# A change to a kernel

A Trainium2 kernel in raw Bass. Each change is traced through the code before it is run; then its result is given, and at the end why.

## The inputs

From the reference program:

~~~python
D_MODEL = 1024
BATCH = 1
SEQ = 256
DEPTH = 2
D_FF = 2816
FFN_HALF = 0.5
DN_HEAD_DIM = 128
DN_HEADS = D_MODEL // 128
DN_WIDTH = DN_HEADS * DN_HEAD_DIM
DN_CONV = 4
DN_CHUNK = 64
SB_HEAD_DIM = 128
SB_HEADS = D_MODEL // 128
SB_WIDTH = SB_HEADS * SB_HEAD_DIM
SB_BLOCK = 128
IN_SIZES = (3 * DN_WIDTH, DN_WIDTH, DN_HEADS, DN_HEADS, SB_WIDTH, SB_WIDTH, SB_WIDTH, D_MODEL, D_MODEL)
N_IN = 4 * DN_WIDTH + 2 * DN_HEADS + 3 * SB_WIDTH + 2 * D_MODEL
RMS_EPS = 1e-6
L2_EPS = 1e-6
GRID_W = 64
Q_BLOCK = 128
ROPE_THETA = 10000.0
EPS = 1e-6
MLA_HEADS = 6
MLA_NOPE = 64
MLA_ROPE = 32
MLA_V = 64
MLA_Q_RANK = 256
MLA_KV_RANK = 128
GQA_HEADS = 6
GQA_KV_HEADS = 2
GQA_DIM = 64
GMLP_GROUPS = 4
GMLP_DIM = 64
GMLP_CHUNK = 128
W_A = MLA_HEADS * MLA_V
W_B = GQA_HEADS * GQA_DIM
W_C = GMLP_GROUPS * GMLP_DIM
D_MIX = W_A + W_B + W_C
IN_SPLITS = (MLA_Q_RANK, MLA_KV_RANK, MLA_ROPE, W_B, GQA_KV_HEADS * GQA_DIM, GQA_KV_HEADS * GQA_DIM, 2 * W_C)
D_IN = 1568
MEM_HEADS = 4
def setup_inputs(seed=0):
    out = dict(first_inputs(seed))
    for name, value in second_inputs(seed + 1).items():
        if name != "x":
            out[name + "_2"] = value
    return out
def setup_inputs(seed=0):
    import zlib
    import numpy as np
    out = dict(_drawn_inputs(seed))
    spreads = {}
    factors = {'mla_q_norm_2': 3.368,
     'gqa_q_norm_2': 4.169,
     'gqa_k_norm_2': 4.681,
     'gmlp_v_norm_2': 3.744,
     'gmlp_b_s_2': 4.189,
     'mem_x_norm_2': 8.0,
     'mem_kv_norm_2': 8.0,
     'ffn_conv_b_2': 8.0}
    for name, (base, spread) in spreads.items():
        noise = np.random.default_rng([zlib.crc32(name.encode()), seed]).standard_normal(out[name].shape)
        drawn = base * np.exp(spread * noise) if base else spread * noise
        out[name] = __import__('jax').numpy.asarray(drawn.astype(out[name].dtype))
    for name, factor in factors.items():
        out[name] = (out[name] * factor).astype(out[name].dtype)
    return out
~~~

## The kernel

This version passes the check below. Parts that the changes do not touch are left out, as marked.

~~~python
from contextlib import ExitStack
from itertools import chain
import numpy as np
import concourse.bass as bass
from concourse import mybir
F32 = mybir.dt.float32
F32R = mybir.dt.float32r
ALU = mybir.AluOpType
ACT = mybir.ActivationFunctionType
AX_X = mybir.AxisListType.X
P = 128
D = 1024
S = 256
ST = S // P
KB = D // P
DFF = 2816
FB = DFF // P
NCH = FB // 2
DEPTH = 2
RING = 3
UNIT = 2048
EPS = 1e-6
HEADS = 8
CHUNK = 64
NPAIR = HEADS // 2
# ... lines 26 to 30 left out
FFN_UNITS = 3 * NCH
V1_FFN1, V1_MIX, V1_FFN2, V1_CONV, V1_ON, V1_SBQ, V1_SBK = 0, 8, 16, 24, 120, 121, 122
# ... lines 33 to 36 left out
LAYER2_TURNS = (MIX2_UNITS + FFN_UNITS) // RING
# ... lines 38 to 67 left out
    before = (j < i).astype(np.float32)
# ... lines 69 to 99 left out
    def link(self, ins):
        self.n += 1
        ins.then_inc(self.sem, 1)
        self.eng.wait_ge(self.sem, self.n)
# ... lines 104 to 106 left out
PRE_ACT = Steps(["sq", "rs"])
# ... lines 108 to 123 left out
M2_ACT = Steps(["sq", "gv", "rs", "wst", "gelu", "vrs", "qa", "kv", "e0"]
               + sum([[f"pt{b}"] + ([f"e{b + 1}"] if b + 1 < M2_BATCHES else []) + (["seg2", "seg0"] if b == M2_SEG_AFTER else [])
                      for b in range(M2_BATCHES)], []) + ["seg1"])
# ... lines 127 to 140 left out
FIRST = [("b", 0), ("a", 0), ("sv", 0)] + pair_units(0) + [("sv", 1)]
DELTA_BG = [pair_units(1) + [("sv", 2), ("sv", 3)], pair_units(2) + [("sq", 0), ("sk", 0)],
            pair_units(3) + [("sq", 1), ("sk", 1), ("ga", 0)],
            [("sq", 2), ("sk", 2), ("ga", 1), ("ga", 2), ("gb", 0), ("gb", 1), ("gb", 2)]]
SB_BG = [[("sq", 3), ("sk", 3), ("ga", 3), ("gb", 3), ("gb", 3.5)], [("wa", c) for c in range(4)]]
LAST = [("wb", c) for c in range(4)] + [("wo", c) for c in range(4)]
MIX1_ORDER = FIRST + sum(DELTA_BG, []) + sum(SB_BG, []) + LAST
MIX1_UNITS = len(MIX1_ORDER)
# ... lines 149 to 151 left out
PIECES = 4
DELTA_WEIGHT = [2, 3, 2] + [1] * 10 + [1.3, 1, 1, 1, 1, 1, 1, 1.5, 2]
SB_WEIGHT = [4, 3, 0]
# ... lines 155 to 159 left out
DELTA_PLAN = sum((plan(numbers(units), DELTA_WEIGHT) for units in DELTA_BG), [])
SB_PLAN = plan(numbers(SB_BG[0]), SB_WEIGHT) + plan(numbers(SB_BG[1]), 3 * SB_WEIGHT)
MEM_PLAN = plan(range(9, 13), [4] + [{"s": 1.5, "t": 0.3, "v": 1.5}[step[0]] for step in scores_order(M2_BATCHES)])
LAYER1_TURNS = (2 * FFN_UNITS + MIX1_UNITS) // RING
def mix1_unit(r):
    kind, c = MIX1_ORDER[r]
    n = 128 if kind in "ba" or (kind, int(c)) == ("gb", 3) else 256
# ... lines 167 to 172 stand in the diff
        def sb(name, shape, dt=F32):
            return ctx.enter_context(nc.sbuf_tensor("sb_" + name, shape, dt))
        def sem(name):
            return ctx.enter_context(nc.semaphore(name))
        ps = ctx.enter_context(nc.psum_tensor("ps", [P, 8, 512], F32))
        raw = sb("raw", [P, RING, UNIT])
        hi = sb("hi", [P, RING, UNIT], F32R)
        lo = sb("lo", [P, RING, UNIT], F32R)
        x = sb("x", [P, ST, D])
        hT_h = sb("hT_h", [P, KB, S], F32R)
        hT_l = sb("hT_l", [P, KB, S], F32R)
        o_h = sb("o_h", [P, KB, S], F32R)
        o_l = sb("o_l", [P, KB, S], F32R)
        qT = sb("qT", [P, KB, S])
        kT = sb("kT", [P, KB, S])
        vT = sb("vT", [P, KB, S])
        zT = sb("zT", [P, KB, S])
        tok = sb("tok", [P, ST, D])
        sq = sb("sq", [P, 2, 512])
        rs = sb("rs", [P, 2, 512])
# ... lines 193 to 195 left out
        levels = sb("levels", [P, 4, 512])
        xinv, plev, mlev, lmat = (levels[:, i, :] for i in range(4))
# ... lines 198 to 200 left out
        vec1 = sb("vec1", [P, P])
# ... lines 202 to 207 left out
        eps_t = sb("eps", [P, 1])
# ... lines 209 to 214 left out
        sqf = sq[:].rearrange("p a n -> p (a n)")
        rsf = rs[:].rearrange("p a n -> p (a n)")
# ... lines 217 to 223 left out
        def cc(name):
            at, w = CONST_AT[name]
            return cst[:, at:at + w]
# ... lines 227 to 240 left out
        hi_ready, lo_ready, unit_done = sem("hi_ready"), sem("lo_ready"), sem("unit_done")
# ... lines 242 to 248 left out
        bank_free = [sem("bank_free0"), sem("bank_free1")]
        rows_act, rows_dve, rows_pe = sem("rows_act"), sem("rows_dve"), sem("rows_pe")
        pre_pe, pre_act, pre_dve = sem("pre_pe"), sem("pre_act"), sem("pre_dve")
        dl_pe, dl_act, dl_dve = sem("delta_pe"), sem("delta_act"), sem("delta_dve")
        sb_pe, sb_act, sb_dve = sem("sb_pe"), sem("sb_act"), sem("sb_dve")
        gates_ready = sem("gates_ready")
        merged_ready = sem("merged_ready")
# ... lines 256 to 275 left out
        def _(sp):
            def load(b, k, src, kk, n):
                slot = k % RING
                sp.wait_ge(lo_ready, RING * b + (k + 1))
                sp.sem_inc(loads_begun, 1)
                dst = raw[:, slot, 0:kk * n].rearrange("p (k n) -> p k n", k=kk)
                sp.dma_start(dst, src).then_inc(raw_loaded[slot], 16)
            def load_heads(b, k, src):
                slot = k % RING
                sp.wait_ge(lo_ready, RING * b + (k + 1))
                sp.sem_inc(loads_begun, 1)
                dst = raw[:, slot, 0:4 * 384].rearrange("p (k j h e) -> p k j h e", k=4, j=3, h=2)
                src = src.rearrange("o (k p) (h j e) -> p (o k) h j e", p=P, h=2, j=3)
                for h in range(2):
                    for j in range(3):
                        done = heads_loaded[k % 2] if h + j else raw_loaded[slot]
                        sp.dma_start(dst[:, :, j, h, :], src[:, :, h, j, :]).then_inc(done, 16)
# ... lines 293 to 323 left out
            with sp.Fori(0, DEPTH) as l:
                sp.wait_ge(x_ready, updates(3 * l + (3 * DEPTH - 1)))
                sp.sem_inc(loads_begun, 1)
# ... lines 327 to 331 left out
                sp.dma_start(lmat[:, 0:S], of_layer("gmlp_v_norm_2", l).partition_broadcast(P).rearrange("p o n -> p (o n)")).then_inc(vec_loaded, 16)
# ... lines 333 to 336 left out
                for at, name in ((V2_GQ, "gqa_q_norm_2"), (V2_GK, "gqa_k_norm_2")):
                    for half in range(2):
                        sp.dma_start(stage[at:at + 1, 0, 64 * half:64 * half + 64], of_layer(name, l)).then_inc(vec_loaded, 16)
# ... lines 340 to 364 left out
                sp.wait_ge(out_ready, t + 1)
                sp.dma_start(out.rearrange("o (t p) d -> p (o t) d", p=P)[:, t, :], result[:, t, :]).then_inc(out_stored, 16)
            sp.wait_ge(out_stored, 16 * ST)
# ... lines 368 to 386 stand in the diff
            pe.wait_ge(ident_loaded, 16)
            mm = nc.tensor.matmul
            def weights(k, kk, n):
                slot = k % RING
                return [w[:, slot, 0:kk * n].rearrange("p (k n) -> p k n", k=kk) for w in (hi, lo)]
            def arrived(b, k):
                pe.wait_ge(lo_ready, RING * b + (k + RING + 1))
# ... lines 394 to 400 left out
            def feature_major(b, k, src, bank, q=None):
# ... lines 402 to 433 left out
            def turn(g, bank):
# ... lines 435 to 471 left out
            def ffn(f, b, gate_read, G0, next_n=None):
# ... lines 473 to 506 left out
                pe.wait_ge(act_ready, F0 + NCH + 1)
# ... lines 508 to 533 left out
            def unit1_parts(l, b, r, q=None):
                kind, c, _, n = mix1_unit(r)
                bank = r % 2
                if r >= 2:
                    pe.wait_ge(bank_free[bank], BANK_UNITS[bank] * l + r // 2)
# ... lines 539 to 541 left out
            def merged_first(l, b, r, bank):
                arrived(b, r)
                w = weights(r, KB, 256)
                for k0, k1 in ((0, 6), (6, KB)):
                    for t in range(ST):
                        tt_ = slice(t * P, (t + 1) * P)
                        for k in range(k0, k1):
                            if t == 0 and k % 2 == 0:
                                pe.wait_ge(merged_ready, 4 * l + (k // 2 + 1))
# ... lines 551 to 558 left out
            def pre(l, half):
                pe.wait_ge(pre_act, PRE_ACT.at(HALVES * l + half, "sq"))
# ... lines 561 to 563 left out
            def delta(l, c):
                g = NPAIR * l + c
                wa = lambda name: pe.wait_ge(dl_act, DELTA_ACT.at(g, name))
                wv = lambda name: pe.wait_ge(dl_dve, DELTA_DVE.at(g, name))
# ... lines 568 to 573 left out
                if c:
                    pe.wait_ge(dl_dve, DELTA_DVE.at(g - 1, "v3"))
                for n, row in enumerate((g_r, beta_r, eg_r)):
                    if n == 2:
                        ins.then_inc(dl_pe, 1)
                        yield
                        if c:
                            pe.wait_ge(dl_dve, DELTA_DVE.at(g - 1, "o"))
                    for i, h in enumerate(heads):
                        ins = mm(ps[:, 4 + n, i * S:(i + 1) * S], ident[0:HEADS, h:h + 1].to_broadcast([HEADS, P]), row[:, :], start=True, stop=True)
                ins.then_inc(dl_pe, 1)
# ... lines 585 to 588 left out
                ins.then_inc(dl_pe, 1)
# ... lines 590 to 593 left out
                ins.then_inc(dl_pe, 1)
# ... lines 595 to 598 left out
                ins.then_inc(dl_pe, 1)
                yield
                for i in range(LEVELS):
# ... lines 602 to 608 left out
                    ins.then_inc(dl_pe, 1)
# ... lines 610 to 617 left out
                    ins.then_inc(dl_pe, 1)
# ... lines 619 to 623 left out
                ins.then_inc(dl_pe, 1)
                yield
                def push(ch):
                    t, half = divmod(ch, 2)
# ... lines 628 to 631 left out
                    ins.then_inc(dl_pe, 1)
# ... lines 633 to 635 left out
                for ch in range(1, 4):
                    t, half = divmod(ch, 2)
# ... lines 638 to 643 left out
                    ins.then_inc(dl_pe, 1)
# ... lines 645 to 649 left out
                for p, (i, t) in enumerate(probs):
# ... lines 651 to 653 left out
                        if ch > 0:
                            c0 = (ch % 2) * CHUNK
                            ins = mm(ps[:, 6 + i, t * P + c0:t * P + c0 + CHUNK], state[:, ch - 1, i, :], of(q_dec, p)[:, c0:c0 + CHUNK],
                                     start=False, stop=ch % 2 == 1)
# ... lines 658 to 664 stand in the diff
                wa = lambda name: pe.wait_ge(sb_act, SB_ACT.at(g, name))
                wv = lambda name: pe.wait_ge(sb_dve, SB_DVE.at(g, name))
                heads = (2 * c, 2 * c + 1)
                pe.wait_ge(pre_dve, HALVES * l + NPAIR + c + 1)
                if c:
                    pe.wait_ge(sb_dve, SB_DVE.at(g - 1, "ex"))
                for i, h in enumerate(heads):
                    mm(ps[:, 4 + i, 0:S], kT[:, h, 0:P], qT[:, h, :], start=True, stop=False, skip_group_check=True)
                    ins = mm(ps[:, 4 + i, S:S + P], kT[:, h, P:S], qT[:, h, P:S], start=False, stop=False, skip_group_check=True)
                ins.then_inc(sb_pe, 1)
                yield
                if c + 1 < NPAIR:
                    pre(l, NPAIR + c + 1)
                wv("nsp")
                for i in range(2):
                    n0 = rsf[:, 384 * i:384 * i + S]
                    n1 = rsf[:, 384 * i + S:384 * (i + 1)]
                    mm(ps[:, 4 + i, 0:S], cc("tri"), n0, start=False, stop=False, skip_group_check=True)
                    mm(ps[:, 4 + i, P:S], cc("ones"), n1, start=False, stop=False, skip_group_check=True)
                    ins = mm(ps[:, 4 + i, S:S + P], cc("tri"), n1, start=False, stop=True, skip_group_check=True)
                ins.then_inc(sb_pe, 1)
                yield
                wa("w")
                for i, h in enumerate(heads):
                    w0 = sqf[:, 384 * i:384 * i + S]
                    w1 = sqf[:, 384 * i + S:384 * (i + 1)]
                    hh = slice(h * P, (h + 1) * P)
                    mm(ps[:, 6, i * S:(i + 1) * S], tok[:, 0, hh], w0, start=True, stop=False, skip_group_check=True)
                    ins = mm(ps[:, 6, i * S + P:(i + 1) * S], tok[:, 1, hh], w1, start=False, stop=True, skip_group_check=True)
                ins.then_inc(sb_pe, 1)
                yield
            def with_units(steps, todo, parts):
                unit = None
                for at, _ in enumerate(steps):
                    for r, part in todo[at] if at < len(todo) else ():
                        if part == 0:
                            unit = parts(r)
                        next(unit)
            def mixer1(l, b, q):
# ... lines 704 to 718 left out
                pe.wait_ge(sb_dve, SB_DVE.at(NPAIR * l + NPAIR - 1, "o"))
# ... lines 720 to 751 left out
            def mixer2(l, b, q):
# ... lines 753 to 760 left out
                product(ps[0:96, 1, S:2 * S], [(col(w, c, 64, 96), hb(c)) for c in range(KB)]).then_inc(unit_done, 1)
# ... lines 762 to 787 left out
                mm(ps[:, 3, :], cc("halves"), flat(kT[:, 5:7, :]), start=True, stop=True).then_inc(m2_pe, 1)
# ... lines 789 to 795 left out
                mm(ps[0:96, 4, 0:S], cc("rot")[64:96, 0:96], zT[64:96, 3, :], start=True, stop=True).then_inc(m2_pe, 1)
# ... lines 797 to 820 left out
                def attention():
                    yield
                    for step in scores_order(M2_BATCHES):
# ... lines 824 to 844 left out
                        elif kind == "t":
                            wa(f"e{beta}")
                            weights_out((sqf, rsf)[beta % 2], 4).then_inc(m2_pe, 1)
# ... lines 848 to 879 left out
            def memory(l, b, q):
# ... lines 881 to 884 left out
                for step in ME_ORDER:
# ... lines 886 to 895 left out
                    elif kind == "t":
# ... lines 897 to 899 left out
                        weights_out((sqf, rsf)[beta % 2], 4 + bank).then_inc(me_pe, 1)
# ... lines 901 to 923 left out
            with pe.Fori(0, DEPTH) as l:
                b = LAYER2_TURNS * l + DEPTH * LAYER1_TURNS
# ... lines 926 to 935 left out
                ffn(l + 2 * DEPTH, bf, gate_used, NCH * l)
        @block.scalar
        def _(act):
# ... lines 939 to 949 stand in the diff
            def stats(src, n, junk=junk):
                for t in range(ST):
                    act.wait_ge(x_ready, 4 * n + (3 + t))
                    own.link(fn(junk[:, t, :], src[:, t, :], ACT.Square, accum_out=ss[:, t:t + 1]))
                    rsqrt(rstd[:, t:t + 1], ss[:, t:t + 1], 1.0 / D).then_inc(rstd_ready, 1)
            def high_pair(q, g, gain, dst, bank):
                act.wait_ge(tr_ready, 4 * q + (g + 1))
                for i in range(2):
                    k = 2 * g + i
                    ins = fn(dst[:, k, :], ps[:, bank, i * S:(i + 1) * S], ACT.Copy, scale=gain(k))
# ... lines 960 to 973 left out
            def take_row(e, bank):
                act.wait_ge(row_turned, e + 1)
                fn(row[:], ps[:, bank, 0:S], ACT.Copy).then_inc(row_ready, 1)
# ... lines 977 to 1002 left out
            def evac1(l, r):
                kind, c, _, n = mix1_unit(r)
                bank = r % 2
                v = ps[:, bank, 0:2 * n].rearrange("p (k n) -> p k n", n=S)
                arena = {"z": zT, "sq": qT, "sk": kT, "ga": zT, "gb": vT}
                if kind == "sv":
                    dst = tok[:, :, S * c:S * (c + 1)]
                elif kind in arena:
                    dst = arena[kind][:, int(2 * c):int(2 * c) + n // P, :]
                else:
                    return
                act.wait_ge(unit_done, RING * b_of(l) + (r + RING + 1))
                fn(dst, v, ACT.Copy).then_inc(bank_free[bank], 1)
            def b_of(l):
                return LAYER1_TURNS * l + NCH
            def freed(l, r):
                act.wait_ge(bank_free[r % 2], BANK_UNITS[r % 2] * l + (r // 2 + 1))
            def pre_squares(l, half):
                c = half % NPAIR
                sl = slice(2 * c, 2 * c + 2)
                if half < NPAIR:
                    for u in pair_units(c):
                        freed(l, MIX1_ORDER.index(u))
                    for buf in (qT, kT, vT, zT):
                        ins = fn(buf[:, sl, :], buf[:, sl, :], ACT.Silu)
                    own.link(ins)
                    act.preload_act_table_set(LOGS)
                else:
                    for kind in ("sq", "sk"):
                        freed(l, MIX1_ORDER.index((kind, c)))
                fn(levels[:, 0, :].rearrange("p (k n) -> p k n", n=S), qT[:, sl, :], ACT.Square)
# ... lines 1034 to 1040 stand in the diff
                wv = lambda name: act.wait_ge(dl_dve, DELTA_DVE.at(g, name))
                wv("diff")
                fn(decay[:], decay[:], ACT.Exp).then_inc(dl_act, 1)
                yield
                yield
                wp("xt")
                fn(xinv[:], ps[:, 2, :], ACT.Copy).then_inc(dl_act, 1)
                yield
                for i in range(LEVELS):
                    wp(f"p{i}")
                    fn(plev[:], ps[:, 3, :], ACT.Copy).then_inc(dl_act, 1)
                    yield
                    yield
                wp("uw")
                fn(u_v[:], ps[:, 2, :], ACT.Copy)
                fn(w_k[:], ps[:, 3, :], ACT.Copy).then_inc(dl_act, 1)
                yield
                yield
                pre_squares(l, c + 1)
                for _ in range(4):
                    yield
                pre_roots(l, c + 1)
                yield
# ... lines 1064 to 1070 stand in the diff
                g = NPAIR * l + c
                wp = lambda name: act.wait_ge(sb_pe, SB_PE.at(g, name))
                wv = lambda name: act.wait_ge(sb_dve, SB_DVE.at(g, name))
                sl = slice(2 * c, 2 * c + 2)
                soft = sqf[:, 0:768]
                if c == 0:
                    act.wait_ge(dl_dve, DELTA_DVE.at(NPAIR * l + NPAIR - 1, "o"))
                else:
                    act.wait_ge(sb_pe, SB_PE.at(g - 1, "pv"))
                wp("z")
                own.link(fn(soft.rearrange("p (i n) -> p i n", i=2), ps[:, 4:6, 0:384], ACT.Abs))
                own.link(fn(soft, soft, ACT.Exp, scale=-1.0))
                fn(soft, soft, ACT.Ln, bias=1.0).then_inc(sb_act, 1)
                if c + 1 < NPAIR:
                    pre_squares(l, NPAIR + c + 1)
                if c == 1:
                    for chunk in (3, 3.5):
                        freed(l, MIX1_ORDER.index(("gb", chunk)))
                    fn(zT[:], zT[:], ACT.Sigmoid)
                    fn(vT[:], vT[:], ACT.Sigmoid).then_inc(gates_ready, 1)
                    act.preload_act_table_set(LOGS)
                yield
                wv("ex")
                fn(soft, soft, ACT.Exp).then_inc(sb_act, 1)
                if c + 1 < NPAIR:
                    pre_roots(l, NPAIR + c + 1)
                yield
                wp("pv")
                if c == 0:
# ... lines 1100 to 1106 stand in the diff
                    for r in late:
                        evac(r)
                    late = []
                    if next(steps, "end") == "end":
                        break
                    for r, part in todo[at] if at < len(todo) else ():
                        if part == 0:
                            if r - 2 in late:
                                late.remove(r - 2)
                                evac(r - 2)
                            split(b, r + 2)
                        if part == PARTS - 1:
                            late.append(r)
                    at += 1
# ... lines 1121 to 1133 stand in the diff
                own.link(fn(e, e, ACT.Exp, scale=-1.0))
                fn(hcol[:, 2:3], hcol[:, 1:2], ACT.Exp)
                fn(e, e, ACT.Ln, bias=1.0).then_inc(rows_act, 1)
                act.wait_ge(rows_dve, ROWS_DVE.at(l, "g"))
                fn(eg_r[:, :], g_r[:, :], ACT.Exp)
# ... lines 1139 to 1151 stand in the diff
                    c = slice(g * UNIT // 4, (g + 1) * UNIT // 4)
                    if g == 0:
                        act.wait_ge(raw_loaded[0], 16)
                        act.wait_ge(unit_done, 1)
                    ins = fn(hi[:, 0, c], raw[:, 0, c], ACT.Copy)
                    high_pair(0, g, gain, hT_h, TURN_BANKS[g])
                ins.then_inc(hi_ready, 1)
            layer1_vectors(act, 0)
            act.wait_ge(eps_ready, 1)
            for l in range(DEPTH):
                own.restart()
                b = LAYER1_TURNS * l
                b2 = b + (FFN_UNITS + MIX1_UNITS) // RING
                gain1 = lambda at: lambda k: vec1[:, at + k:at + k + 1]
                act.preload_act_table_set(LOGS)
                if l == 0:
# ... lines 1168 to 1171 left out
                    split(b, 1)
                    take_row(0, ROW_BANK)
                    split(b, 2)
                    split(b, 3)
                else:
                    split(b, 0)
                    split(b, 1)
                    for g in range(2):
                        high_pair(3 * l, g, gain1(V1_FFN1), hT_h, AFTER_FFN_BANKS[g])
# ... lines 1181 to 1188 stand in the diff
                q = 3 * l + 2
                split(b2, 0)
                high_pair(q, 0, gain1(V1_FFN2), hT_h, TURN_BANKS[0])
                split(b2, 1)
                for g in range(1, 3):
                    high_pair(q, g, gain1(V1_FFN2), hT_h, TURN_BANKS[g])
                enter(2 * l + 1, q, q, gain1(V1_FFN2), TURN_BANKS, ROW_BANK, 3, lambda i: split(b2, 2 + i))
                ffn(2 * l + 1, b2, AFTER_MIX_GATE)
            def done(b, r):
# ... lines 1198 to 1204 stand in the diff
                sig = lambda ins: ins.then_inc(m2_act, 1)
                two = lambda v: v.rearrange("p (k n) -> p k n", n=S)
                act.wait_ge(heads_loaded[0], 80 * l + 80)
                two_next(b, 0)
                done(b, 0)
                fn(zT[:, 0:2, :], two(ps[:, 0, :]), ACT.Copy)
                fn(kT[:, 0:2, :], two(ps[:, 0, :]), ACT.Square)
# ... lines 1212 to 1214 left out
                fn(zT[:, 2, :], ps[:, 1, 0:S], ACT.Copy)
                fn(kT[:, 2, :], ps[:, 1, 0:S], ACT.Square)
                fn(zT[64:96, 3, :], ps[64:96, 1, S:2 * S], ACT.Copy)
# ... lines 1218 to 1256 left out
                def mem_out(r):
# ... lines 1258 to 1260 left out
                    fn(dst, two(ps[:, 7 - m, :]), ACT.Copy).then_inc(mem_kv, 1)
# ... lines 1262 to 1280 left out
            def attention(order, wp, wv, sig, scale, pts, bank, after):
                for step in order:
                    kind, beta = step[0], int(step[1:])
                    w = beta % 2
                    if kind == "s":
                        wv(f"mx{beta}")
                        pbuf = (sqf, rsf)[w]
                        for i in range(2 * ST):
                            ins = fn(pbuf[:, i * S:(i + 1) * S], ps[:, 2 * w + i // ST, (i % ST) * S:(i % ST + 1) * S], ACT.Exp,
                                     bias=negmax[:, w, i:i + 1], scale=scale(beta), accum_out=psum_p[:, w, i:i + 1])
# ... lines 1291 to 1297 left out
            def memory(l, b, n, q):
# ... lines 1299 to 1301 left out
                two = lambda v: v.rearrange("p (k n) -> p k n", n=S)
# ... lines 1303 to 1313 left out
            def conv_ffn(l, b):
# ... lines 1315 to 1324 left out
                with act.Fori(1, NCH - 2) as j:
                    split(b + j, 4)
                    split(b + j, 5)
                    silu(j + 1)
                    split(b + j, 6)
                split(b + (NCH - 2), 4)
                split(b + (NCH - 2), 5)
                silu(NCH - 1)
            def gain2(at):
                return lambda k: vec2[:, at + k:at + k + 1]
            with act.Fori(0, DEPTH) as l:
                own.restart()
                b = LAYER2_TURNS * l + DEPTH * LAYER1_TURNS
                n, q = 3 * l + 3 * DEPTH, 5 * l + 3 * DEPTH
                act.preload_act_table_set(LOGS)
                act.wait_ge(mem_loaded, 16 * l + 16)
                for t in range(ST):
# ... lines 1342 to 1348 stand in the diff
                high(q + 1, gain2(V2_MEMKV), o_h, 4)
                mixer2(l, b)
                high(q + 2, gain2(V2_ON), o_h)
# ... lines 1352 to 1355 left out
                split(bf, 0)
                split(bf, 1)
                for g in range(2):
                    high_pair(q + 4, g, gain2(V2_FFN), hT_h, TURN_BANKS[g])
                enter(2 * l + (2 * DEPTH + 1), n + 2, q + 4, gain2(V2_FFN), TURN_BANKS, ROW_BANK, 2, lambda i: split(bf, 2 + i))
# ... lines 1361 to 1363 left out
        def _(dve):
            own = Own(dve, dve_own)
            V = nc.vector
            tt, stt, ts = V.tensor_tensor, V.scalar_tensor_tensor, V.tensor_scalar
            def scaled(src, n):
                for t in range(ST):
                    dve.wait_ge(rstd_ready, ST * n + (t + 1))
                    ts(tok[:, t, :], src[:, t, :], rstd[:, t:t + 1], None, ALU.mult).then_inc(xn_ready, 1)
# ... lines 1372 to 1384 left out
            def halve(h, l_, src):
                own.link(V.tensor_copy(h, src))
                return tt(l_, src, h.bitcast(F32), ALU.subtract)
# ... lines 1388 to 1390 left out
            def add_ffn(f, b, scale, lows=None):
                for at, (n, t) in enumerate(PIECE_ORDER):
                    if at < 3:
                        dve.wait_ge(half_done, 3 * f + (at + 1))
                    else:
                        dve.wait_ge(unit_done, RING * b + (FFN_UNITS + RING))
                    c = slice(512 * n, 512 * (n + 1))
                    stt(out=x[:, t, c], in0=ps[:, 4 + 2 * t + n, :], scalar=scale, in1=x[:, t, c],
                        op0=ALU.mult, op1=ALU.add).then_inc(x_ready, 1)
# ... lines 1400 to 1428 left out
            def freed(l, r):
                dve.wait_ge(bank_free[r % 2], BANK_UNITS[r % 2] * l + (r // 2 + 1))
            def evac1(l, b, r, blocks=(0, 1)):
                kind, c, _, n = mix1_unit(r)
                bank = r % 2
                sl = slice(int(2 * c), int(2 * c) + 2)
                if kind in ("z", "sq", "sk", "sv", "ga", "gb", "b"):
                    return
                dve.wait_ge(unit_done, RING * b + (r + RING + 1))
                src = ps[:, bank, :].rearrange("p (k n) -> p k n", n=S)
                if kind in ("q", "k", "v"):
                    dst = {"q": qT, "k": kT, "v": vT}[kind]
                    w = lambda j, i: vec1[:, V1_CONV + 24 * j + 8 * "qkv".index(kind) + 2 * c + i:][:, 0:1]
                    for i in blocks:
                        ins = ts(dst[:, 2 * c + i, :], src[:, i, :], w(3, i), None, ALU.mult)
                    own.link(ins)
                    for j in (2, 1, 0):
                        d = 3 - j
                        for i in blocks:
                            o = dst[:, 2 * c + i, d:S]
                            ins = stt(out=o, in0=src[:, i, 0:S - d], scalar=w(j, i), in1=o, op0=ALU.mult, op1=ALU.add)
                        if j:
                            own.link(ins)
                    if 1 in blocks:
                        ins.then_inc(bank_free[bank], 1)
                elif kind == "wa":
# ... lines 1455 to 1467 stand in the diff
                    dve.wait_ge(x_ready, 4 * (3 * l + 2) + (r - (MIX1_UNITS - 5)))
                    dve.sem_inc(bank_free[bank], 1)
            def pre_norm(l, half):
# ... lines 1471 to 1477 stand in the diff
                else:
                    stt(out=q, in0=q, scalar=gcol[:, 0:1], in1=rq, op0=ALU.mult, op1=ALU.mult)
                    stt(out=k, in0=k, scalar=vec1[:, V1_SBK:V1_SBK + 1], in1=rk, op0=ALU.mult, op1=ALU.mult).then_inc(pre_dve, 1)
            def delta(l, c):
                g = NPAIR * l + c
                wp = lambda name: dve.wait_ge(dl_pe, DELTA_PE.at(g, name))
                wa = lambda name: dve.wait_ge(dl_act, DELTA_ACT.at(g, name))
                me = lambda name: dve.wait_ge(dl_dve, DELTA_DVE.at(g, name))
                heads = (2 * c, 2 * c + 1)
                sl = slice(2 * c, 2 * c + 2)
# ... lines 1488 to 1491 left out
                two = lambda v: v.rearrange("p (k n) -> p k n", n=S)
# ... lines 1493 to 1495 left out
                ins.then_inc(dl_dve, 1)
# ... lines 1497 to 1504 left out
                tt(four(yinv[:]), over(ident, 4), four(mlev[:]), ALU.subtract).then_inc(dl_dve, 1)
                me("lt")
                tt(four(mlev[:]), four(lmat[:]), over(cc("inv1"), 4), ALU.mult).then_inc(dl_dve, 1)
# ... lines 1508 to 1511 left out
                for i in range(LEVELS):
                    wp(f"p{i}")
                    if i + 1 < LEVELS:
                        tt(four(mlev[:]), four(lmat[:]), over(cc(f"inv{i + 2}"), 4), ALU.mult).then_inc(dl_dve, 1)
# ... lines 1516 to 1518 left out
                    else:
                        tt(two(q_dec[:]), qT[:, sl, :], two(ps[:, 6, :]), ALU.mult).then_inc(dl_dve, 1)
                    yield
                    wp(f"q{i}")
                    if i + 1 < LEVELS:
                        tt(xinv[:], xinv[:], ps[:, 5, :], ALU.subtract).then_inc(dl_dve, 1)
                    tt(yinv[:], yinv[:], ps[:, 2, :], ALU.subtract).then_inc(dl_dve, 1)
# ... lines 1526 to 1529 left out
                V.tensor_copy(state[:, 0, :, :], ps[:, 4, 0:S].rearrange("p (i n) -> p i n", i=2)).then_inc(dl_dve, 1)
                yield
                for ch in range(1, 4):
                    t, half = divmod(ch, 2)
                    rr = slice(64 * half, 64 * half + 64)
                    wp(f"ws{ch}")
                    u = pair(u_v, rr, t)
                    tt(u, u, ps[rr, 5, 0:S].rearrange("p (i n) -> p i n", i=2), ALU.subtract).then_inc(dl_dve, 1)
                    yield
                    if ch < 3:
                        wp(f"kv{ch}")
                        me(f"s{ch - 1}")
                        for i in range(2):
                            ins = stt(out=state[:, ch, i, :], in0=state[:, ch - 1, i, :], scalar=egl[:, i, ch:ch + 1],
                                      in1=ps[:, 4, i * P:(i + 1) * P], op0=ALU.mult, op1=ALU.add)
                        ins.then_inc(dl_dve, 1)
                        yield
# ... lines 1547 to 1559 stand in the diff
                wp = lambda name: dve.wait_ge(sb_pe, SB_PE.at(g, name))
                wa = lambda name: dve.wait_ge(sb_act, SB_ACT.at(g, name))
                sl = slice(2 * c, 2 * c + 2)
                two = lambda v: v.rearrange("p (k n) -> p k n", n=S)
                pair = lambda v: v.rearrange("p (i n) -> p i n", i=2)
                soft, neg = sqf[:, 0:768], rsf[:, 0:768]
                wa("soft")
                own.link(stt(out=pair(neg), in0=ps[:, 4:6, 0:384], scalar=0.0, in1=pair(soft), op0=ALU.max, op1=ALU.add))
                tt(pair(neg), pair(neg), over(cc("sbneg"), 2), ALU.mult).then_inc(sb_dve, 1)
                yield
                wp("tri")
                stt(out=pair(soft), in0=ps[:, 4:6, 0:384], scalar=0.0, in1=over(cc("sbadd"), 2), op0=ALU.min, op1=ALU.add).then_inc(sb_dve, 1)
                if c + 1 < NPAIR:
                    pre_norm(l, NPAIR + c + 1)
                yield
                wa("o")
                tt(hT_l[:, sl, :], two(ps[:, 6, :]), hT_h[:, sl, :].bitcast(F32), ALU.subtract).then_inc(sb_dve, 1)
                yield
            def with_units(steps, todo, l, b):
                late = []
                for at, _ in enumerate(steps):
                    if late:
                        evac1(l, b, *late.pop(0))
                    for r, part in todo[at] if at < len(todo) else ():
                        while part == 0 and late and late[0][0] <= r - 2:
                            evac1(l, b, *late.pop(0))
                        if part == PARTS - 1:
                            late += [(r, (0,)), (r, (1,))] if mix1_unit(r)[0] in ("q", "k", "v") else [(r,)]
                while late:
                    evac1(l, b, *late.pop(0))
            def mixer1(l, b):
# ... lines 1591 to 1594 left out
                ts(y, ps[h8, 1, 0:S], hcol[:, 0:1], None, ALU.add).then_inc(bank_free[1], 1)
# ... lines 1596 to 1625 left out
            V.memset(eps_t[:], EPS).then_inc(eps_ready, 1)
            for t in range(ST):
                dve.wait_ge(x_loaded[t], 16)
                dve.sem_inc(x_ready, 2)
            dve.sem_inc(act_ready, 1)
# ... lines 1631 to 1633 left out
            for l in range(DEPTH):
# ... lines 1635 to 1637 left out
                if l == 0:
# ... lines 1639 to 1641 left out
                    for g in range(4):
# ... lines 1643 to 1645 left out
                        if g == 3:
                            ins.then_inc(lo_ready, 1)
# ... lines 1648 to 1662 left out
            def mixer2(l, b, q):
# ... lines 1664 to 1680 left out
                t1 = rs[r, 0, 0:S]
# ... lines 1682 to 1734 left out
                for m in range(4):
                    dve.wait_ge(unit_done, RING * b + (13 + m + RING + 1))
                    c = slice(S * m, S * (m + 1))
                    src = ps[:, 4 + m % 2, :].rearrange("p (t n) -> p t n", n=S)
                    tt(x[:, :, c], x[:, :, c], src, ALU.add).then_inc(x_ready, 1)
# ... lines 1740 to 1746 left out
            def memory(l, b, n, q):
# ... lines 1748 to 1752 left out
                for m in range(2):
                    dve.wait_ge(unit_done, RING * b + (17 + m + RING + 1))
                    two = lambda v: v.rearrange("p (k n) -> p k n", n=S)
# ... lines 1756 to 1765 left out
                for beta in range(ME_BATCHES):
                    wa(f"oh{beta}")
                    sl = slice(2 * beta, 2 * beta + 2)
                    sig(tt(o_l[:, sl, :], ps[:, 2 * beta, :].rearrange("p (k n) -> p k n", n=S), o_h[:, sl, :].bitcast(F32), ALU.subtract))
                for at, (m, t) in enumerate(PIECE_ORDER):
# ... lines 1771 to 1775 left out
                    tt(x[:, t, c], x[:, t, c], ps[:, 4 + 2 * m + t, :], ALU.add).then_inc(x_ready, 1)
# ... lines 1777 to 1780 left out
            def conv_ffn(l, b):
                F0, G0 = NCH * l + 2 * NCH * DEPTH, NCH * l
                def convolve(dst, bank, blk):
                    for i in range(2):
                        c0, src = i * S, ps[:, bank, i * S:(i + 1) * S]
# ... lines 1786 to 1799 left out
                def chunk(bb, kg, ku, kd, j, parts=act_parts):
# ... lines 1801 to 1807 left out
                    convolve(mlev, 1, 2 * j + FB).then_inc(up_used, 1)
# ... lines 1809 to 1843 left out
            for t in range(ST):
                dve.wait_ge(rstd_ready, ST * (2 * DEPTH) + (t + 1))
                stt(out=result[:, t, :], in0=x[:, t, :], scalar=rstd[:, t:t + 1], in1=gain_row, op0=ALU.mult, op1=ALU.mult).then_inc(out_ready, 1)
# ... lines 1847 to 1863 left out
~~~

## The check

Each version is built for the chip and then run in the instruction-level simulator with its race detector on. The run must end, and the outputs must be finite and agree with the reference within bounds. A version can fail by a data race, a semaphore race, a deadlock, NaN or inf, wrong values, a read of memory that it has not written, or a refusal by the build. The simulator fills memory that was never written with NaN and refuses most reads of bytes that still belong to an earlier tile. The race detector takes semaphore waits and drains, with what follows from them, as order. Queue order serves between TensorE's matmuls and transposes, except in the row-tile case below; on another engine it does not order a compute instruction's write after an earlier compute instruction's read, whatever the distance. It also counts as data races, when nothing orders them, two engines on one PSUM bank and 32-partition quadrant, reads included; two matmuls from different row tiles of one tiling mode into one bank and quadrant; and two Pool instructions in which different Q7 cores both read or both write the same 16 partitions, the cores being counted from each operand's start partition. A wait on an engine's compute instruction covers its earlier compute instructions. Most reads of SBUF or PSUM bytes last written under another tensor's name are refused, padding included.

## Change 1, to the kernel above

~~~diff
--- before.py
+++ after.py
@@ -167,6 +167,12 @@
     start = {"q": 0, "k": D, "v": 2 * D, "z": 3 * D, "b": B_COL, "a": A_COL, "sq": SB_COL, "sk": SB_COL + D,
              "sv": SB_COL + 2 * D, "ga": GA_COL, "gb": GB_COL, "wa": 0, "wb": 0, "wo": 0}[kind]
     return kind, c, start + int(256 * c), n
+def mix1_width(r):
+    return KB * mix1_unit(r)[3] if r < MIX1_UNITS else UNIT
+MIX2_WIDTHS = [2048, 1280, 1536, 1536, 2048, 2048, 2048, 1152, 768] + [UNIT] * 12
+FFN_WIDTHS = [UNIT] * FFN_UNITS
+WIDTHS = (DEPTH * (FFN_WIDTHS + [mix1_width(r) for r in range(MIX1_UNITS)] + FFN_WIDTHS)
+          + DEPTH * (MIX2_WIDTHS + FFN_WIDTHS))
 def build_program(nc, a, const, out):
     ctx = ExitStack()
     with ctx:
@@ -368,19 +374,18 @@
         @block.gpsimd
         def _(pool):
             pool.sem_inc(lo_ready, RING)
-            def low_parts(slot):
-                for i in range(PIECES):
-                    c = slice(i * UNIT // PIECES, (i + 1) * UNIT // PIECES)
+            for u, width in enumerate(WIDTHS):
+                if u == 0:
+                    continue
+                slot = u % RING
+                pool.wait_ge(hi_ready, u + 1)
+                if u < RING:
+                    pool.wait_ge(lo_ready, RING + u)
+                pieces = -(-width // (UNIT // PIECES))
+                for i in range(pieces):
+                    c = slice(width * i // pieces, width * (i + 1) // pieces)
                     ins = nc.gpsimd.tensor_tensor(lo[:, slot, c], raw[:, slot, c], hi[:, slot, c].bitcast(F32), ALU.subtract)
                 ins.then_inc(lo_ready, 1)
-            for slot in range(1, RING):
-                pool.wait_ge(hi_ready, slot + 1)
-                pool.wait_ge(lo_ready, RING + slot)
-                low_parts(slot)
-            with pool.Fori(1, DEPTH * (LAYER1_TURNS + LAYER2_TURNS)) as turn:
-                for slot in range(RING):
-                    pool.wait_ge(hi_ready, RING * turn + (slot + 1))
-                    low_parts(slot)
         @block.tensor
         def _(pe):
             pe.sem_inc(unit_done, RING)
@@ -658,7 +663,9 @@
                 ins.then_inc(dl_pe, 1)
                 yield
                 wa("osq")
-                mm(ps[:, 2, :], cc("ones"), sq[:, 0, :], start=True, stop=True).then_inc(dl_pe, 1)
+                for i in range(2):
+                    ins = mm(ps[:, 6 + i, S:2 * S], cc("ones"), sq[:, 0, i * S:(i + 1) * S], start=True, stop=True)
+                ins.then_inc(dl_pe, 1)
                 yield
             def stick(l, c):
                 g = NPAIR * l + c
@@ -939,11 +946,13 @@
             own = Own(act, act_own)
             fn = nc.scalar.activation
             LOGS = "natural_log_exp_and_others"
-            def split(b, k):
+            def split(b, k, width=UNIT):
                 slot = k % RING
                 act.wait_ge(raw_loaded[slot], 16 * b + 16 * (k // RING + 1))
                 act.wait_ge(unit_done, RING * b + (k + 1))
-                fn(hi[:, slot, :], raw[:, slot, :], ACT.Copy).then_inc(hi_ready, 1)
+                fn(hi[:, slot, 0:width], raw[:, slot, 0:width], ACT.Copy).then_inc(hi_ready, 1)
+            def mix_split(b, r):
+                split(b, r, mix1_width(r))
             def rsqrt(dst, src, scale, to=None):
                 own.link(fn(dst, src, ACT.Ln, bias=eps_t[:, 0:1], scale=scale))
                 return fn(dst, dst, ACT.Exp, scale=-0.5)
@@ -1034,7 +1043,7 @@
                 fn(levels[:, 1, :].rearrange("p (k n) -> p k n", n=S), kT[:, sl, :], ACT.Square).then_inc(pre_act, 1)
             def pre_roots(l, half):
                 act.wait_ge(pre_pe, HALVES * l + half + 1)
-                rsqrt(levels[:, 2:4, :], ps[:, 2:4, :], 1.0 if half < NPAIR else 1.0 / P).then_inc(pre_act, 1)
+                rsqrt(ps[:, 2:4, :], ps[:, 2:4, :], 1.0 if half < NPAIR else 1.0 / P).then_inc(pre_act, 1)
             def delta(l, c):
                 g = NPAIR * l + c
                 wp = lambda name: act.wait_ge(dl_pe, DELTA_PE.at(g, name))
@@ -1064,7 +1073,8 @@
                 wp("o")
                 fn(sq[:, 0, :].rearrange("p (k n) -> p k n", n=S), ps[:, 6:8, 0:S], ACT.Square).then_inc(dl_act, 1)
                 wp("osum")
-                rsqrt(rs[:, 0, :], ps[:, 2, :], 1.0 / P).then_inc(dl_act, 1)
+                own.link(fn(rs[:, 0, :].rearrange("p (k n) -> p k n", n=S), ps[:, 6:8, S:2 * S], ACT.Ln, bias=eps_t[:, 0:1], scale=1.0 / P))
+                fn(rs[:, 0, :], rs[:, 0, :], ACT.Exp, scale=-0.5).then_inc(dl_act, 1)
                 yield
                 yield
             def stick(l, c):
@@ -1100,7 +1110,7 @@
                     act.wait_ge(unit_done, RING * b_of(l) + (MIX1_ORDER.index(("gb", 3.5)) + RING + 1))
                 fn(hT_h[:, sl, :], ps[:, 6, :].rearrange("p (k n) -> p k n", n=S), ACT.Copy).then_inc(sb_act, 1)
                 yield
-            def with_units(steps, todo, b, evac):
+            def with_units(steps, todo, b, evac, split=split):
                 late = []
                 at = 0
                 while True:
@@ -1121,13 +1131,13 @@
             def plain(l, b, units):
                 for r in units:
                     if r + 2 < MIX1_UNITS:
-                        split(b, r + 2)
+                        mix_split(b, r + 2)
                     evac1(l, r)
             def mixer1(l, b):
-                split(b, 2)
+                mix_split(b, 2)
                 act.wait_ge(unit_done, RING * b + (0 + RING + 1))
                 fn(beta_r[:, :], ps[0:HEADS, 0, 0:S], ACT.Exp, scale=-1.0).then_inc(bank_free[0], 1)
-                split(b, 3)
+                mix_split(b, 3)
                 freed(l, 1)
                 y, e = sq[0:HEADS, 0, 0:S], sq[0:HEADS, 0, S:2 * S]
                 own.link(fn(e, y, ACT.Abs))
@@ -1139,13 +1149,13 @@
                 d = sq[0:HEADS, 1, S:2 * S]
                 fn(d, d, ACT.Exp).then_inc(rows_act, 1)
                 plain(l, b, range(2, len(FIRST) - 1))
-                split(b, len(FIRST) + 1)
+                mix_split(b, len(FIRST) + 1)
                 pre_squares(l, 0)
                 evac1(l, len(FIRST) - 1)
                 pre_roots(l, 0)
-                with_units(chain(*(delta(l, c) for c in range(NPAIR))), DELTA_PLAN, b, lambda r: evac1(l, r))
+                with_units(chain(*(delta(l, c) for c in range(NPAIR))), DELTA_PLAN, b, lambda r: evac1(l, r), mix_split)
                 act.wait_ge(dl_dve, DELTA_DVE.count * (NPAIR * l) + DELTA_DVE.count * NPAIR)
-                with_units(chain(*(stick(l, c) for c in range(NPAIR))), SB_PLAN, b, lambda r: evac1(l, r))
+                with_units(chain(*(stick(l, c) for c in range(NPAIR))), SB_PLAN, b, lambda r: evac1(l, r), mix_split)
                 plain(l, b, range(MIX1_UNITS - len(LAST), MIX1_UNITS))
             def first_high(gain):
                 for g in range(4):
@@ -1181,8 +1191,8 @@
                     enter(2 * l, 3 * l, 3 * l, gain1(V1_FFN1), AFTER_FFN_BANKS, AFTER_FFN_ROW, 2, lambda i: split(b, 2 + i))
                 ffn(2 * l, b)
                 act.preload_act_table_set(LOGS)
-                split(b + NCH, 0)
-                split(b + NCH, 1)
+                mix_split(b + NCH, 0)
+                mix_split(b + NCH, 1)
                 stats(x, 3 * l + 1)
                 high(3 * l + 1, gain1(V1_MIX), hT_h)
                 mixer1(l, b + NCH)
@@ -1198,7 +1208,7 @@
                 act.wait_ge(unit_done, RING * b + (r + RING + 1))
             def two_next(b, r):
                 if r + 2 < MIX2_UNITS:
-                    split(b, r + 2)
+                    split(b, r + 2, MIX2_WIDTHS[r + 2])
             def mixer2(l, b):
                 wp = lambda name: act.wait_ge(m2_pe, M2_PE.at(l, name))
                 wv = lambda name: act.wait_ge(m2_dve, M2_DVE.at(l, name))
@@ -1342,7 +1352,7 @@
                     own.link(fn((sqf, rsf)[t], memx[:, t, :], ACT.Square, accum_out=ss[:, 6 + t:7 + t]))
                     rsqrt(rstd[:, 6 + t:7 + t], ss[:, 6 + t:7 + t], 1.0 / D).then_inc(mem_rstd, 1)
                 split(b, 0)
-                split(b, 1)
+                split(b, 1, MIX2_WIDTHS[1])
                 stats(x, n)
                 act.wait_ge(vec_ready, l + (DEPTH + 1))
                 high(q, gain2(V2_MIX), hT_h)
@@ -1455,13 +1465,11 @@
                     dve.wait_ge(gates_ready, l + 1)
                     tt(zT[:, sl, :], zT[:, sl, :], src, ALU.mult).then_inc(bank_free[bank], 1)
                 elif kind == "wb":
-                    t1 = sqf[:, 0:512]
-                    t2 = rsf[:, 0:512]
-                    k2 = lambda v: v.rearrange("p (k n) -> p k n", n=S)
-                    tt(k2(t1), vT[:, sl, :], src, ALU.mult).then_inc(bank_free[bank], 1)
-                    freed(l, r)
-                    own.link(tt(k2(t2), k2(t1), zT[:, sl, :], ALU.add))
-                    halve(o_h[:, sl, :], o_l[:, sl, :], k2(t2)).then_inc(merged_ready, 1)
+                    own.link(tt(src, vT[:, sl, :], src, ALU.mult))
+                    own.link(tt(src, src, zT[:, sl, :], ALU.add))
+                    halve(o_h[:, sl, :], o_l[:, sl, :], src).then_inc(merged_ready, 1)
+                    dve.wait_ge(merged_ready, NPAIR * l + (int(c) + 1))
+                    dve.sem_inc(bank_free[bank], 1)
                 else:
                     cc_ = slice(S * c, S * (c + 1))
                     tt(x[:, :, cc_], x[:, :, cc_], src, ALU.add).then_inc(x_ready, 1)
@@ -1471,7 +1479,7 @@
                 dve.wait_ge(pre_act, PRE_ACT.at(HALVES * l + half, "rs"))
                 c = half % NPAIR
                 q, k = qT[:, 2 * c:2 * c + 2, :], kT[:, 2 * c:2 * c + 2, :]
-                rq, rk = (v.rearrange("p (k n) -> p k n", n=S) for v in (mlev, lmat))
+                rq, rk = (ps[:, 2 + i, :].rearrange("p (k n) -> p k n", n=S) for i in range(2))
                 if half < NPAIR:
                     stt(out=q, in0=q, scalar=float(P) ** -0.5, in1=rq, op0=ALU.mult, op1=ALU.mult)
                     tt(k, k, rk, ALU.mult).then_inc(pre_dve, 1)
@@ -1547,13 +1555,10 @@
                 pre_norm(l, c + 1)
                 yield
                 wa("ors")
-                t1 = sq[:, 1, :]
-                for i in range(2):
-                    ins = stt(out=t1[:, i * S:(i + 1) * S], in0=ps[:, 6 + i, 0:S], scalar=vec1[:, V1_ON:V1_ON + 1], in1=rs[:, 0, i * S:(i + 1) * S],
-                              op0=ALU.mult, op1=ALU.mult)
-                own.link(ins)
-                own.link(tt(two(t1), two(t1), zT[:, sl, :], ALU.mult))
-                halve(o_h[:, sl, :], o_l[:, sl, :], two(t1)).then_inc(dl_dve, 1)
+                t1 = ps[:, 6:8, 0:S]
+                own.link(stt(out=t1, in0=t1, scalar=vec1[:, V1_ON:V1_ON + 1], in1=two(rs[:, 0, :]), op0=ALU.mult, op1=ALU.mult))
+                own.link(tt(t1, t1, zT[:, sl, :], ALU.mult))
+                halve(o_h[:, sl, :], o_l[:, sl, :], t1).then_inc(dl_dve, 1)
                 yield
             def stick(l, c):
                 g = NPAIR * l + c
~~~

### Trace

**Step 1. Inventory.**
- `WIDTHS`: a static width per unit of the weight ring.
- Pool: rolled loop replaced by one over `WIDTHS`; touches `lo`, `raw`, `hi`, `hi_ready`, `lo_ready`.
- PE `delta`: the "osum" matmul moves from bank 2 to columns S:2S of banks 6 and 7.
- ACT `split`: takes a width; `mix_split` is added.
- `pre_roots`: output goes in place to banks 2 and 3, not `levels[:, 2:4]`.
- ACT `delta`: Ln reads banks 6:8, columns S:2S.
- `with_units`, `plain`, `mixer1`, `two_next`: narrower splits.
- DVE "wb": works in place in its PSUM bank; `bank_free` is raised at the end.
- `pre_norm`: reads banks 2 and 3.
- DVE `delta` end: works in place in `ps[:, 6:8, 0:S]`.

**Step 2. Unit count.** `FIRST` has 3+4+1 = 8 units if `pair_units` gives q, k, v, z. `DELTA_BG` gives 6+6+7+7 = 26, `SB_BG` 5+4, `LAST` 8: 51 in all. One layer-1 pass is 33+51+33 = 117 = 3·39. `MIX2_WIDTHS` has 9+12 = 21, and 21+33 = 54 = 3·18. Total 342, equal to the old 3·2·(39+18), so `slot = u % RING` agrees with the turn numbering.

**Step 3. Pool waits.** For u=1 the waits are hi_ready ≥ 2 and lo_ready ≥ 4: 3 from `pool.sem_inc` and 1 from the DVE for unit 0. For u=2 it is 5. For u=3 only hi_ready ≥ 4, as in the old turn 1, slot 0. The last is hi_ready ≥ 342. Is overwriting `lo` ordered after PE reads? ACT's `split` waits `unit_done` before `hi_ready`, so Pool inherits it. Each operand starts at partition 0, so a core stays on its own 16 partitions.

**Step 4. Pieces.** Width 2048 gives 4 of 512; 1280 gives 3 with cuts 426 and 853; 1152 gives 3 of 384; 768 gives 2; 1024 gives 2. The pieces cover the width exactly, and the last one increments.

**Step 5. Does ACT split at the same width, in the same order?** In mixer 1: units 0, 1, then 2 and 3, `plain` over 2..6 splits 4..8, then 9; the plans start at r=8 and split 10 onward; `plain` over 43..50 ends with 50. Every one passes through `mix_split`. Units b, a and the two "gb" halves have n=128, hence 1024 columns. In mixer 2: unit 0 full, unit 1 with 1280, then `two_next` for the other narrow ones.

**Step 6. Are the mixer-2 widths what PE reads?** Unit 1 holds 128+32 columns: 8·160 = 1280, and `col(w, c, 64, 96)` ends at 160. Units 2 and 3 are `load_heads`, 4·384 = 1536. The key and value part is 8·256, the gMLP two units of 2048, the query-rank part 2·576 = 1152, the kv-rank part 768. The load lines for several of these are left out; the shapes match the constants 256, 128, 6·96 and 6·128.

**Step 7. osum in banks 6 and 7.** `start=True` clears written bits over the whole bank. Is the o group still open? PE waits `wa("osq")`, whose ACT Square waited `wp("o")`, and the last o matmul has `stop=ch % 2 == 1`. Data outside the output is not cleared, as the Trainium skill's PSUM page says, and o is only read, or written by the DVE, afterwards. The DVE is held at `wa("ors")`, so PE, ACT and DVE take these banks in turn. The halves map i → `sq[:, 0, i*S:(i+1)*S]`, matching the `(k n)` layout of `rs[:, 0, :]`.

**Step 8. DVE tail of `delta`.** `stt` has one PSUM tensor input, with `rs` in SBUF and the scalar a pointer; the next `tt` pairs PSUM with `zT`; `halve` copies from PSUM, then subtracts the SBUF `h`. All PSUM writes are fp32. Both in-place steps are linked. The final increment is "o", and PE of the next pair waits DELTA_DVE "o" of g-1 before writing bank 6. For stick 0, ACT waits that "o" before the step that PE's `wa("w")` needs, so the bank 6 write follows.

**Step 9. Banks 2 and 3 now live until `pre_norm`.** Who could overwrite them early? Inside `delta` c, after `pre`, the printed chain uses banks 5 (ws), 6 and 7 (o). The old osum in bank 2 would have collided, and it has moved. In the next pair PE waits "o" of g-1, which the DVE issues after `pre_norm(l, c + 1)`, and a wait on a later DVE instruction covers earlier ones; only banks 4 and 5 are written before that wait in the printed rows. For pair 0 the matmuls on normalised `kT` need `pre_dve`; that line is left out.

**Step 10. Same banks in `stick`.** PE begins with `pe.wait_ge(pre_dve, HALVES * l + NPAIR + c + 1)`, then issues `pre(l, NPAIR + c + 1)` into them. At c=0 that is 5 halves done, the last of them half 4. At c=2, `pre` of half 7 follows the normalisation of half 6. Nothing in stick's printed matmuls touches bank 2 or 3.

**Step 11. `rsqrt(ps, ps)`.** ACT waits `pre_pe`; Ln in place is linked before Exp, which increments `pre_act`. The DVE waits "rs". ACT later reads only banks 6:8, so no engine shares banks 2 and 3 with the DVE read. Each DVE instruction in `pre_norm` has a single PSUM tensor. `levels[:, 2:4]` loses a writer and its reader together.

**Step 12. "wb" removed waits.** The old `freed(l, r)` ordered `t1` and the earlier "wa" writes to `zT`. Now `own.link` on the first product covers both. The second is linked, and `halve` reads `src` twice. Does PE reuse the bank too soon? `bank_free` is raised by `dve.sem_inc` only after `merged_ready` ≥ 4l+c+1, which the final subtraction meets; at l=1, c=3 that is 8.

**Step 13. Cycle or semaphore race at "wb"?** Wo 0 (r=47, bank 1) needs wb 2 (r=45) freed, then `merged_ready` up to 4l+4 from wb 3 (r=46), which sits in bank 0 with its own inputs. Nothing in that chain waits for wo 0. Only the DVE raises `merged_ready`, and the same `sem_inc` form already serves "wo".

**Step 14. Weighing.** No fault was found. The riskiest access is the DVE read of banks 2 and 3 in `pre_norm`; it is closed by the `pre_dve` wait in `stick` and by the g-1 "o" wait in `delta`. The remaining doubt lies in left-out lines: pair 0's `pre_dve` wait and some mixer-2 loads. The forecast is a pass.

Verdict before the run: it passes the check (chance of passing: 86 in 100).

### Result

The version passed the check. It also gave the right result on a Trainium2 chip.

## Why change 1 passed

A near version failed with a data race:

~~~text
PsumBankConflict: PSUM bank conflict (core 0): PE WRITE(ps) and the earlier DVE READ(ps) both use PSUM bank 2, partitions 0-31, and nothing orders them: the earlier instruction is DVE instruction #191 and engine PE is only synchronized with DVE instructions through #190.
[cut]
~~~

From that version to this one:

~~~diff
--- before.py
+++ after.py
@@ -664,5 +664,7 @@
                 yield
                 wa("osq")
-                mm(ps[:, 2, :], cc("ones"), sq[:, 0, :], start=True, stop=True).then_inc(dl_pe, 1)
+                for i in range(2):
+                    ins = mm(ps[:, 6 + i, S:2 * S], cc("ones"), sq[:, 0, i * S:(i + 1) * S], start=True, stop=True)
+                ins.then_inc(dl_pe, 1)
                 yield
             def stick(l, c):
@@ -1072,5 +1074,6 @@
                 fn(sq[:, 0, :].rearrange("p (k n) -> p k n", n=S), ps[:, 6:8, 0:S], ACT.Square).then_inc(dl_act, 1)
                 wp("osum")
-                rsqrt(rs[:, 0, :], ps[:, 2, :], 1.0 / P).then_inc(dl_act, 1)
+                own.link(fn(rs[:, 0, :].rearrange("p (k n) -> p k n", n=S), ps[:, 6:8, S:2 * S], ACT.Ln, bias=eps_t[:, 0:1], scale=1.0 / P))
+                fn(rs[:, 0, :], rs[:, 0, :], ACT.Exp, scale=-0.5).then_inc(dl_act, 1)
                 yield
                 yield
~~~

The change keeps the root results in PSUM: `rsqrt(ps[:, 2:4, :], ps[:, 2:4, :], ...)` fills banks 2 and 3, and `pre_norm` on the DVE now reads them there instead of `mlev` and `lmat`. In `delta` that read comes shortly before `wa("ors")`, while PE's sum of squares waits only `wa("osq")`. ACT's Square needs `wp("o")`, not `pre_norm`, so nothing holds PE behind the DVE.

In the near version that matmul still wrote `ps[:, 2, :]`. The message reports exactly a PE write and an earlier DVE read of bank 2, with PE synchronised only through DVE #190, one short of #191. It names no source lines, but the diff above moves no other PE write out of bank 2, and of the printed DVE reads of bank 2 only the first one in `pre_norm` is new since the kernel before the change, which passed with the sum in bank 2.

Here the sum goes to `ps[:, 6 + i, S:2 * S]` and ACT reads `ps[:, 6:8, S:2 * S]`. Banks 6 and 7 pass in turn: Square by ACT, matmul by PE after "osq", Ln by ACT after "osum", DVE after "ors". The next pair's printed bank 6 write waits DELTA_DVE "o" of `g - 1`, which also covers `pre_norm`.

The rule is the checker's, and the Trainium skill's PSUM page agrees: two engines on one bank and quadrant must be ordered. In the kernel before the change, `pre_norm` read SBUF, so bank 2 was free for the sum. The near version on a chip: not run.

The trace in hindsight. Step 9 decided it: it asks who overwrites banks 2 and 3 early and finds that the old sum in bank 2 "would have collided, and it has moved", which the near version's message bears out.

Step 11 is false in "ACT later reads only banks 6:8": `evac1` reads bank `r % 2`, and the next pair's ACT reads `ps[:, 2, :]` after `wp("xt")`. Those reads of bank 2 follow new PE products, so its conclusion survives.

The recounted figures hold: 51, 117, 21, 54 and 342 units, and the pieces of 1280, 1152 and 768. Step 2 assumed the contents of `pair_units`; steps 6 and 9 leaned on left-out loads and on pair 0's `pre_dve` wait. The pass settles those doubts for the check.

To carry over. When a value that another engine reads is moved from SBUF into the PSUM bank that produced it, list every later writer of that bank, and every later reader on another engine, and find the wait that puts each one after the new read.
